# A change to a kernel

A Trainium2 kernel in Tile. Each change is traced through the code before it is run; then its result is given, and at the end why.

## The inputs

From the reference program:

~~~python
D_MODEL = 1024
BATCH = 1
SEQ = 256
DEPTH = 2
CHUNK = 64
Q_BLOCK = 128
N_HEADS = 4
HEAD_DIM = 128
BRANCH_W = N_HEADS * HEAD_DIM
RET_DK = HEAD_DIM
RET_DV = HEAD_DIM
GLA_DK = HEAD_DIM // 2
GLA_DV = HEAD_DIM
GLA_LOWRANK = 16
GLA_TAU = 16.0
FOX_D = HEAD_DIM
N_BRANCH = 3
D_FF = 2816
CONV_W = 3
ROPE_BASE = 10000.0
EPS = 1e-6
IN_SPLITS = (
    N_HEADS * RET_DK, N_HEADS * RET_DK, N_HEADS * RET_DV, N_HEADS * RET_DV,
    N_HEADS * GLA_DK, N_HEADS * GLA_DK, N_HEADS * GLA_DV, GLA_LOWRANK, N_HEADS * GLA_DV,
    N_HEADS * FOX_D, N_HEADS * FOX_D, N_HEADS * FOX_D, N_HEADS,
)
IN_W = sum(IN_SPLITS)
F32 = jnp.float32
DEPTH_2 = 4
N_MIXERS = 4
N_A = (DEPTH_2 + 3) // 4
N_B = (DEPTH_2 + 2) // 4
N_C = (DEPTH_2 + 1) // 4
N_D = DEPTH_2 // 4
A_HEADS = 4
A_DV = D_MODEL // A_HEADS
A_DK = A_DV // 2
A_CHUNK = 64
A_IN = 2 * A_HEADS * A_DK + 2 * A_HEADS * A_DV + 2 * A_HEADS
B_HEAD_DIM = 64
B_Q_HEADS = D_MODEL // B_HEAD_DIM
B_KV_HEADS = B_Q_HEADS // 8
def setup_inputs(seed=0):
    out = dict(first_inputs(seed))
    for name, value in second_inputs(seed + 1).items():
        if name != "x":
            out[name + "_2"] = value
    return out
def setup_inputs(seed=0):
    import zlib
    import numpy as np
    out = dict(_drawn_inputs(seed))
    spreads = {}
    factors = {'norm1_g': 5.105,
     'norm2_g': 5.948,
     'b_gla_a': 6.857,
     'b_fox_f': 7.097,
     'ret_norm_g': 8.0,
     'gla_norm_g': 8.0,
     'q_norm_g': 8.0,
     'k_norm_g': 8.0,
     'b_mg': 8.0,
     'b_conv': 8.0,
     'ada_b_2': 5.1,
     'mlstm_norm_2': 64.0,
     'swa_sinks_2': 8.0,
     'hgrn_lower_bounds_2': 5.799,
     'hgrn_norm_2': 8.0,
     'diff_norm_2': 87.958}
    for name, (base, spread) in spreads.items():
        noise = np.random.default_rng([zlib.crc32(name.encode()), seed]).standard_normal(out[name].shape)
        drawn = base * np.exp(spread * noise) if base else spread * noise
        out[name] = jnp.asarray(drawn.astype(out[name].dtype))
    for name, factor in factors.items():
        out[name] = (out[name] * factor).astype(out[name].dtype)
    return out
~~~

## The kernel

This version passes the check below. Parts that the changes do not touch are left out, as marked.

~~~python
import math
from contextlib import ExitStack
import numpy as np
import concourse.bass as bass
import concourse.tile as tile
from concourse import mybir
F32 = mybir.dt.float32
F32R = mybir.dt.float32r
BF16 = mybir.dt.bfloat16
I32 = mybir.dt.int32
AF = mybir.ActivationFunctionType
ALU = mybir.AluOpType
AX = mybir.AxisListType
PSUM = bass.MemoryType.PSUM
D = 1024
S = 256
# ... lines 17 to 19 left out
ALPHA = 8.0 ** 0.25
LAM_INIT = 0.8 - 0.6 * math.exp(-0.9)
# ... lines 22 to 27 stand in the diff
    OFFS.append(OFFS[-1] + _n)
(RQ, RK, RV, RG, GQ, GK, GV, GLR, GG, FQ, FK, FV, FFO) = OFFS[:13]
# ... lines 30 to 38 left out
def dense_specs():
    specs = []
    def add(name, kt, get, blocks):
        specs.append(dict(name=name, kt=kt, get=get, blocks=blocks))
    def tiles(name, kt, n, get, group=4):
        b = [(k, f * 128, 128) for k, f in group_order(kt, group)]
        b += [(k, f * 128, 128) for f in range(group, n) for k in range(kt)]
        add(name, kt, get, b)
        specs[-1].update(n=n, group=group)
    def chunks(name, get, lo, width, n=1):
        add(name, 8, get, [(k, lo + c * width, width) for c in range(n) for k in range(8)])
        specs[-1].update(n=n, width=width)
    def together(name, get, cs, step=1):
        add(name, 8, get, [(k, lo, w) for k0 in range(0, 8, step) for lo, w in cs for k in range(k0, k0 + step)])
        specs[-1].update(cs=cs, step=step)
    def pad(w, pieces, width=128):
        out = np.zeros((w.shape[0], width), w.dtype)
        for at, lo, n in pieces:
# ... lines 57 to 87 left out
    def ffn(i4):
        tiles(f"fi{i4}", 8, 2 * NF,
              lambda i: i["ffn_w_in_2"][i4].reshape(D, 2, NF, 128).transpose(0, 2, 1, 3).reshape(D, 2 * FF))
        tiles(f"fo{i4}", NF, 8, lambda i: i["ffn_w_out_2"][i4])
    tiles("ml_s", 8, 1, lambda i: pad(i["mlstm_w_in_2"][0], [(0, 3072, 4), (32, 3076, 4)]), 0)
    chunks("ml_v", lambda i: i["mlstm_w_in_2"][0], 1024, 512, 2)
    tiles("ml_qk", 8, 8,
          lambda i: i["mlstm_w_in_2"][0][:, :1024].reshape(D, 2, 4, 128).transpose(0, 2, 1, 3).reshape(D, 1024), 0)
# ... lines 96 to 104 stand in the diff
    tiles("hg_qf0", 8, 4, lambda i: qf(i)[:, :512])
    chunks("hg_v", lambda i: i["hgrn_w_in_2"][0], 2048, 512, 2)
    tiles("hg_qf1", 8, 12, lambda i: qf(i)[:, 512:], 0)
# ... lines 108 to 116 stand in the diff
    for s in specs:
        s["at"] = at
        s["cols"] = sum(w for _, _, w in s["blocks"])
# ... lines 120 to 128 left out
        for lo in range(0, cols, UNIT):
# ... lines 130 to 132 left out
ADA_ORDER = [(0, g * 8 + j) for j in range(8) for g in (1, 0)] + [
# ... lines 134 to 143 left out
def col_layout():
    names = []
    for l in range(2):
        names += [(f"n1{l}", 8), (f"n2{l}", 8), (f"ba{l}", 48), (f"rn{l}", 4), (f"gn{l}", 1),
                  (f"qn{l}", 1), (f"kn{l}", 1), (f"bmg{l}", 24), (f"cw{l}", 66), (f"cb{l}", 22),
# ... lines 149 to 155 stand in the diff
        at += w
    return off, at
def pack_cols(x):
    off, total = col_layout()
# ... lines 160 to 173 left out
        put(f"ba{2 + i}", x["ada_b_2"][i]); put(f"lg{i}", x["ln_g_2"][i]); put(f"lb{i}", x["ln_b_2"][i])
    put("mn", x["mlstm_norm_2"][0]); put("hn", x["hgrn_norm_2"][0]); put("dn", x["diff_norm_2"][0])
# ... lines 176 to 183 stand in the diff
def constants():
    p = np.arange(128)
    c = np.arange(128)
    tabs = {}
# ... lines 188 to 190 left out
    inv = np.float32(10000.0) ** (-np.arange(64, dtype=np.float32) / np.float32(64))
    ang = (t.astype(np.float32)[None, :] * inv[:, None].astype(np.float32)).astype(np.float64)
# ... lines 193 to 196 left out
    before = (j // 64) < (i // 64)
# ... lines 198 to 208 left out
    for L in (1, 2, 4, 8, 16):
# ... lines 210 to 216 stand in the diff
    off, at, out = {}, 0, []
    for n, v in tabs.items():
        off[n] = at
# ... lines 220 to 222 left out
class Kern:
    def __init__(self, ctx, tc, args, stop=None, tap=None):
        self.tc, self.nc, self.ctx = tc, tc.nc, ctx
# ... lines 226 to 230 left out
        self.ko, kc, _ = constants()
# ... lines 232 to 238 stand in the diff
        self.psd = ctx.enter_context(tc.tile_pool(name="psd", bufs=4, space=PSUM))
        self.psm = ctx.enter_context(tc.tile_pool(name="psm", bufs=4, space=PSUM))
        self.specs, _ = dense_specs()
        self.si = 0
        self.bg = list(range(len(ADA_ORDER)))
        self.credit = 0.0
        self.fill = []
# ... lines 246 to 249 left out
        self.masks = self.pc.tile([128, 512], BF16, name="masks")
        self.cb = self.pc.tile([128, D], F32, name="cb")
        self.X = [self.pc.tile([128, S], F32, name=f"X{f}") for f in range(8)]
# ... lines 253 to 266 stand in the diff
        self.mod = [self.pc.tile([128, 48], F32, name=f"mod{l}") for l in range(6)]
        self.junk = self.pc.tile([128, D], BF16, name="junk")
    def silu_c(self, b):
        for lo in (0, 512):
# ... lines 271 to 285 left out
    def k(self, name, n, lo=0):
        o = self.ko[name] + lo
        return self.const[:, o:o + n]
    def mask(self, name, n=128):
        o = {"ident": 0, "cmT": 128, "band": 256, "cm": 384}[name]
        return self.masks[:, o:o + n]
    def col(self, name, i=0, n=1):
        o = self.co[name] + i
        return self.cols[:, o:o + n]
    def t2(self, shape=(128, 512), dt=F32):
        t = self.p2.tile([128, 516], dt, tag="t2", name="t2")
        if len(shape) == 2:
            return t[:, :shape[1]]
        return t[:, :shape[1] * shape[2]].rearrange("p (a b) -> p a b", a=shape[1])
    def t1(self, shape=(128, S), dt=F32):
        return self.p1.tile(list(shape), dt, tag="t1", name="t1")
    def tt(self, shape):
        n = shape[1] if len(shape) == 2 else shape[1] * shape[2]
        if n >= 64:
            t = self.t1()[:, :n]
            return t if len(shape) == 2 else t.rearrange("p (a b) -> p a b", a=shape[1])
        return self.pt.tile(list(shape), F32, tag="n%d" % n, name="nr")
    def dps(self):
        return self.psd.tile([128, 512], F32, tag="d", name="dps")
    def mps(self):
        return self.psm.tile([128, 512], F32, tag="m", name="mps")
# ... lines 312 to 327 left out
        last = max(n for n, (a, j) in enumerate(ADA_ORDER) if a == l and j // 8 == g)
# ... lines 329 to 337 left out
    def modcols(self, l, g, add=0.0, f=0, n=8):
# ... lines 339 to 367 left out
        pos = self.cpos
# ... lines 369 to 375 left out
    def split(self, src, scale=None):
# ... lines 377 to 388 left out
        mm(pt, lhsT=h, rhs=x[:, 0], start=first, stop=False)
        mm(pt, lhsT=h, rhs=x[:, 1], start=False, stop=False)
        mm(pt, lhsT=low, rhs=x[:, 0], start=False, stop=last)
    def mm3n(self, pt, wb, x, sl, first, last):
        (h, low), mm = wb, self.nc.tensor.matmul
        mm(pt, lhsT=x[:, 0, sl], rhs=h, start=first, stop=False)
        mm(pt, lhsT=x[:, 0, sl], rhs=low, start=False, stop=False)
        mm(pt, lhsT=x[:, 1, sl], rhs=h, start=False, stop=last)
    def pinned(self):
        ctx = ExitStack()
# ... lines 399 to 401 left out
    def step(self, n=1):
        for _ in range(n):
            if self.fill:
                self.fill.pop(0)()
    def drain(self):
        while self.fill:
            self.step()
    def dense_tile(self, xs, kt, pump):
        pt = self.dps()[:, :S]
        for kk in range(kt):
# ... lines 412 to 414 left out
    def dense_T(self, name, xs, evac, pump=0.5):
        s = self.begin(name)
        n, kt, group = s["n"], s["kt"], s["group"]
        norm = xs if isinstance(xs, dict) else None
# ... lines 419 to 444 left out
        w, kt = s["width"], s["kt"]
# ... lines 446 to 457 left out
        for i, (_, w) in enumerate(s["cs"]):
            pts.append([(self.dps() if i < 2 else self.mps())[:, :w] for _ in range(2)])
        xs, step = [], s["step"]
# ... lines 461 to 467 left out
        for ev, pp in zip(evacs, pts):
# ... lines 469 to 495 left out
        self.nc.tensor.matmul(st, lhsT=self.mask("ident"), rhs=self.mask("cm", 1).to_broadcast([128, w]),
                              start=True, stop=False)
# ... lines 498 to 500 left out
        for th in range(2):
# ... lines 502 to 505 left out
        for th in range(2):
# ... lines 507 to 533 left out
    def factors(self, A, B, centred):
        nc = self.nc
        ab = self.pt.tile([128, 2, 8, 2], F32R, tag="ab", name="ab")
        for i, src in enumerate((A if centred else B, B)):
            sc = -1.0 if centred and i == 0 else 1.0
            nc.vector.tensor_scalar(out=ab[:, 0, :, i], in0=src, scalar1=sc, scalar2=None, op0=ALU.mult)
            nc.vector.scalar_tensor_tensor(out=ab[:, 1, :, i], in0=src, scalar=sc, in1=ab[:, 0, :, i].bitcast(F32),
                                           op0=ALU.mult, op1=ALU.subtract)
        return ab
# ... lines 543 to 571 left out
    def transposed(self, src, n=2):
        pt = self.mps()[:, :S]
        for th in range(2):
            self.nc.tensor.transpose(pt[:, th * 128:(th + 1) * 128], src(th), self.k("ident", 128))
        return pt
    def head_stats(self, po, nh):
        nc = self.nc
        ss = self.tt([128, 2 * nh])
        w = po[0].shape[1] // nh
        for th in range(2):
            for h in range(nh):
                self.act(out=self.junk[:, :w], in_=po[th][:, h * w:(h + 1) * w], func=AF.Square,
                                     accum_out=ss[:, th * nh + h:th * nh + h + 1])
        return ss
    def inv_rms(self, ss, n, w, eps):
        self.nc.gpsimd.tensor_scalar(out=ss, in0=ss, scalar1=1.0 / w, scalar2=eps, op0=ALU.mult, op1=ALU.add)
        return self.rsqrt_n(ss, n)
    def scaled(self, po, r, nh):
        out = []
        for th in range(2):
            t = self.t2([128, 512])
            w = 512 // nh
            self.nc.vector.tensor_tensor(
                out=t.rearrange("p (h w) -> p h w", h=nh), in0=po[th].rearrange("p (h w) -> p h w", h=nh),
                in1=r[:, th * nh:(th + 1) * nh].unsqueeze(2).to_broadcast([128, nh, w]), op=ALU.mult)
            out.append(t)
        return out
    def branch(self, on, nt, gcol, mul, at=None):
# ... lines 600 to 616 left out
    def act(self, **kw):
        return self.nc.scalar.activation(**kw)
    def copy_to(self, out, src, i=[0]):
        i[0] += 1
        if i[0] % 2:
            self.nc.scalar.copy(out, src)
        else:
            self.nc.vector.tensor_copy(out, src)
# ... lines 625 to 630 left out
    def rms_begin(self, l, g0, gname):
        A, B = self.modcols(l, g0 + 1, 1.0), self.modcols(l, g0)
        self.nc.vector.tensor_tensor(out=A, in0=A, in1=self.col(f"{gname}{l}", 0, 8), op=ALU.mult)
        return dict(A=A, B=B, ab=self.factors(A, B, False), st=self.stats(False), y=[], later=[])
# ... lines 635 to 640 left out
        def known():
            rs, _ = self.spread(r, False)
            return dict(fix=self.fixer(rs, None), after=[
                lambda f=f: self.modulated(self.X[f], norm["A"], norm["B"], f, rs) for f in range(8)])
        norm["known"] = known
        return norm
    def hybrid(self, l, norm, last):
# ... lines 648 to 697 left out
                    nc.tensor.transpose(pt[:, h * 128:(h + 1) * 128], t[:, h * 128:(h + 1) * 128], self.k("ident", 128))
# ... lines 699 to 774 left out
        pos = []
        sums = self.tt([128, 8])
# ... lines 777 to 788 left out
            nc.tensor.matmul(sp[:, n - 128:n], lhsT=self.mask("ident"), rhs=self.mask("cm"),
                             start=False, stop=True)
# ... lines 791 to 796 left out
                nc.tensor.transpose(tp[:, j * 128:(j + 1) * 128], p[:, j * 128:(j + 1) * 128], self.k("ident", 128))
# ... lines 798 to 807 left out
        fill = [lambda h=h, th=th: fox(h, th) for h in range(4) for th in range(2)] + [fox_out]
# ... lines 809 to 832 left out
        rq, _ = rotated(f"rq{l}", hx)
# ... lines 834 to 836 left out
        self.drain()
# ... lines 838 to 867 left out
        on = {}
# ... lines 869 to 887 left out
        sg, sr, bg, br = [], [], [], []
        self.fill = [lambda p=p: gla_state(p) for p in range(2)] + [lambda s=s: gla_out(s) for s in range(2)] + [
            lambda h=h: ret(h) for h in range(4)]
# ... lines 891 to 904 left out
        self.drain()
# ... lines 906 to 930 left out
        hid, keep = [], {}
# ... lines 932 to 949 left out
        nxt = None if last else self.rms_begin(l + 1, 0, "n1")
# ... lines 951 to 957 left out
    def first_layer(self, evacs):
# ... lines 959 to 964 left out
        rs, _ = self.spread(self.moments(st, False, 1e-6), False)
        B, A = self.mod[0][:, 0:8], self.mod[0][:, 8:16]
# ... lines 967 to 976 left out
    def first_modulated(self, l):
        nc = self.nc
        A, B = self.modcols(l, 1, 1.0), self.modcols(l, 0)
        out = []
        for f in range(8):
# ... lines 982 to 985 left out
            nc.scalar.copy(t[:, 0], hf)
            nc.vector.tensor_tensor(out=t[:, 1], in0=hf, in1=t[:, 0].bitcast(F32), op=ALU.subtract)
# ... lines 988 to 994 stand in the diff
        lg, lb = self.col(f"lg{i}", s * 8, 8), self.col(f"lb{i}", s * 8, 8)
        if nxt:
            nl, ng = nxt
            A, B = self.modcols(nl, ng + 1, 1.0), self.modcols(nl, ng)
            c4 = self.pt.tile([128, 32], F32, tag="c4", name="c4", bufs=2)
            cA, cB, aG, aB = (c4[:, q * 8:q * 8 + 8] for q in range(4))
            with self.pinned():
                nc.vector.tensor_tensor(out=cA, in0=lg, in1=A, op=ALU.mult)
                nc.vector.tensor_tensor(out=cB, in0=lb, in1=A, op=ALU.mult)
# ... lines 1004 to 1011 stand in the diff
        ns = self.t1()
        def two(ap):
            return ap.rearrange("p (a b) -> p a b", a=2)
        def evac(f, pt):
            nc.vector.scalar_tensor_tensor(out=z[f], in0=two(pt), scalar=G[:, f:f + 1], in1=two(self.X[f]),
                                           op0=ALU.mult, op1=ALU.add)
            if f == 0:
                sh = self.mps()[:, :S]
# ... lines 1020 to 1026 stand in the diff
        r = self.moments(st, True, 1e-5)
        def normal(f, rs, q):
            nc.vector.tensor_tensor(out=z[f], in0=z[f], in1=two(rs), op=ALU.mult)
            nc.vector.tensor_tensor(out=z[f], in0=z[f], in1=two(q), op=ALU.subtract)
        def tile(f, rs, q):
            normal(f, rs, q)
            t = self.t2([128, 2, S], F32R)
            u = self.t1()
            self.act(out=two(u), in_=z[f], func=AF.Identity, scale=cA[:, f:f + 1], bias=cB[:, f:f + 1])
            nc.scalar.copy(t[:, 0], u)
            nc.vector.tensor_tensor(out=t[:, 1], in0=u, in1=t[:, 0].bitcast(F32), op=ALU.subtract)
            return t
        def residual(f):
            self.act(out=two(self.X[f]), in_=z[f], func=AF.Identity, scale=aG[:, f:f + 1], bias=aB[:, f:f + 1])
        def known():
            rs, q = self.spread(r, True)
            return dict(fix=self.fixer(rs, q), after=[lambda f=f: tile(f, rs, q) for f in range(8)])
        if nxt is None:
            rs, q = self.spread(r, True)
            for f in range(8):
# ... lines 1047 to 1060 stand in the diff
            f, second = divmod(n, 2)
            if not second:
                keep[0] = self.silu(pt)
            else:
                u = keep[0]
# ... lines 1066 to 1072 stand in the diff
        rows, lf, t0 = self.t1(), self.t1(), self.t1()
        nc.vector.memset(rows, 0.0)
        irow, F, G, one = self.t1(), self.t1(), self.t1(), self.t1()
        nc.vector.memset(one[0:4], 1.0)
        bg = self.col("bg")
# ... lines 1078 to 1095 left out
        for th in range(2):
# ... lines 1097 to 1099 left out
        vn = [self.pv.tile([128, 4, 257], F32, tag="v", name="v") for _ in range(2)]
        for th in range(2):
# ... lines 1102 to 1110 left out
            nc.tensor.matmul(ep[:, 0:128], lhsT=self.mask("ident"), rhs=self.mask("cmT"), start=False, stop=True)
            nc.tensor.matmul(ep[:, 256:384], lhsT=ident[0:4, h:h + 1].to_broadcast([4, 128]), rhs=G[0:4, 128:256],
                             start=True, stop=False)
            nc.tensor.matmul(ep[:, 256:384], lhsT=self.mask("ident"), rhs=self.mask("cmT"), start=False, stop=True)
# ... lines 1115 to 1119 left out
        def head(h):
# ... lines 1121 to 1124 left out
            A = E[h]
# ... lines 1126 to 1159 left out
        def evac_o(f, pt):
# ... lines 1161 to 1165 left out
            ys.append(self.split(t, nw[:, f:f + 1]))
        self.dense_T("ml_o", hx, evac_o)
# ... lines 1168 to 1180 stand in the diff
        rest = 2 * math.pi
        for bits in (5, 12, 19, None):
            c = rest if bits is None else math.floor(rest * 2 ** bits) / 2 ** bits
# ... lines 1184 to 1199 stand in the diff
        for l in range(2):
            qg = self.pc.tile([128, 1], F32, name=f"qg{l}")
            nc.vector.tensor_scalar(out=qg, in0=self.col(f"qn{l}"), scalar1=128 ** -0.5, scalar2=None, op0=ALU.mult)
            hb = self.pc.tile([128, 24], F32, name=f"hb{l}")
# ... lines 1204 to 1211 stand in the diff
        nc = self.nc
        hl = self.col("hlb", 0, 32).rearrange("p (r f) -> p r f", r=4)
        e = self.pc.tile([128, 4, 8], F32, name="hge")
# ... lines 1215 to 1219 left out
        nc.vector.reciprocal(out=sm, in_=sm)
# ... lines 1221 to 1230 left out
        lm = self.pc.tile([128, 4], F32, name="lm")
        nc.vector.scalar_tensor_tensor(out=self.junk[:, 0:64], in0=lv[:, 0:64], scalar=1.0, in1=lv[:, 64:128],
                                       op0=ALU.mult, op1=ALU.mult, accum_out=lm[:, 0:1])
        nc.vector.scalar_tensor_tensor(out=self.junk[:, 0:64], in0=lv[:, 128:192], scalar=1.0, in1=lv[:, 192:256],
                                       op0=ALU.mult, op1=ALU.mult, accum_out=lm[:, 1:2])
        self.act(out=lm[:, 0:2], in_=lm[:, 0:2], func=AF.Exp)
        nc.vector.tensor_tensor(out=lm[:, 2:3], in0=lm[:, 1:2], in1=lm[:, 0:1], op=ALU.subtract)
# ... lines 1238 to 1352 stand in the diff
        ident = self.k("ident", 128)
# ... lines 1354 to 1357 left out
        tiles = {}
# ... lines 1359 to 1362 left out
        def evac(n, pt):
            h, second = divmod(n, 2)
# ... lines 1365 to 1472 left out
        vn = [self.pv.tile([128, D], F32, tag="v", name="v") for _ in range(2)]
        def evac_v(c, th, pt):
            nc.scalar.copy(vn[th][:, c * 512:(c + 1) * 512], pt)
        hx = self.dense_T("hg_qf0", norm, evac)
# ... lines 1477 to 1481 left out
        def evac_g(f, pt):
            sg = self.silu(pt)
            yt = self.transposed(lambda th: store[f // 4][th][:, (f % 4) * 128:(f % 4 + 1) * 128])
            z = self.t1()
            nc.vector.scalar_tensor_tensor(out=z, in0=yt, scalar=nw[:, f:f + 1], in1=sg, op0=ALU.mult, op1=ALU.mult)
# ... lines 1487 to 1569 stand in the diff
        stop = self.stop
        norm = None
        for l in range(2):
            norm = self.hybrid(l, norm, l == 1)
            if stop == f"h{l}":
                return self.finish()
        hx = self.first_modulated(2)
        for i, mixer in enumerate((self.mlstm, self.swa, self.hgrn, self.diff)):
            ys = mixer(hx)
            nxt = (2 + i, 3)
            last = stop == f"m{i}"
            hx = self.residual_norm(("ml_w", "sw_w", "hg_w", "df_w")[i], ys, i, 0, None if last else nxt)
# ... lines 1582 to 1588 stand in the diff
        for f in range(8):
            self.nc.sync.dma_start(out=self.out_d[:, f], in_=self.X[f])
def prepare(inputs):
    inputs = {k: np.asarray(v) for k, v in inputs.items()}
# ... lines 1593 to 1599 stand in the diff
        "ada": pack_ada(inputs),
        "w": pack_dense(inputs),
# ... lines 1602 to 1619 left out
~~~

## The check

Each version is built for the chip and then run in the instruction-level simulator with its race detector on. The run must end, and the outputs must be finite and agree with the reference within bounds. A version can fail by a data race, a semaphore race, a deadlock, NaN or inf, wrong values, a read of memory that it has not written, or a refusal by the build. The simulator fills memory that was never written with NaN and refuses most reads of bytes that still belong to an earlier tile. Tile gives a tile its slot at its first write; tiles of one tag take their slots in the order in which the code first writes them, while other ready work may be reordered; a deadlock over slots is found when the kernel is built. The race detector takes semaphore waits and drains, with what follows from them, as order. Queue order serves between TensorE's matmuls and transposes, except in the row-tile case below; on another engine it does not order a compute instruction's write after an earlier compute instruction's read, whatever the distance. It also counts as data races, when nothing orders them, two engines on one PSUM bank and 32-partition quadrant, reads included; two matmuls from different row tiles of one tiling mode into one bank and quadrant; and two Pool instructions in which different Q7 cores both read or both write the same 16 partitions, the cores being counted from each operand's start partition. A wait on an engine's compute instruction covers its earlier compute instructions. Most reads of SBUF or PSUM bytes last written under another tensor's name are refused, padding included.

## Change 1, to the kernel above

~~~diff
--- before.py
+++ after.py
@@ -22,6 +22,7 @@
 BIG = -1.0e30
 UNIT = 1024
 SPL = 1024
+HALVES = ((0, 0, 128), (1, 128, 256))
 SPLITS = (512, 512, 512, 512, 256, 256, 512, 16, 512, 512, 512, 512, 4)
 OFFS = [0]
 for _n in SPLITS:
@@ -96,9 +97,9 @@
     tiles("ml_o", 8, 8, lambda i: i["mlstm_w_in_2"][0][:, 2048:3072], 0)
     tiles("ml_w", 8, 8, lambda i: i["mlstm_w_out_2"][0])
     ffn(0)
-    together("sw_kq", lambda i: i["swa_w_in_2"][0], [(1024, 256), (0, 512)], 2)
-    chunks("sw_q", lambda i: i["swa_w_in_2"][0], 512, 512)
-    tiles("sw_w", 8, 8, lambda i: i["swa_w_out_2"][0])
+    pairs = [h * 64 + e for t in range(8) for h in (t, 8 + t) for e in range(64)]
+    tiles("sw_in", 8, 10, lambda i: i["swa_w_in_2"][0][:, list(range(1024, 1280)) + pairs])
+    tiles("sw_w", 8, 8, lambda i: i["swa_w_out_2"][0][pairs])
     ffn(1)
     def qf(i):
         return i["hgrn_w_in_2"][0][:, :2048].reshape(D, 2, 8, 128).transpose(0, 2, 1, 3).reshape(D, 2048)
@@ -108,9 +109,11 @@
     tiles("hg_g", 8, 8, lambda i: i["hgrn_w_in_2"][0][:, 3072:], 0)
     tiles("hg_w", 8, 8, lambda i: i["hgrn_w_out_2"][0])
     ffn(2)
-    together("df_k", lambda i: i["diff_w_in_2"][0], [(1024, 512), (1536, 512)])
+    def kq(i):
+        return i["diff_w_in_2"][0][:, :2048].reshape(D, 2, 8, 128)[:, ::-1].transpose(0, 2, 1, 3).reshape(D, 2048)
+    tiles("df_kq0", 8, 4, lambda i: kq(i)[:, :512])
     chunks("df_v", lambda i: i["diff_w_in_2"][0], 2048, 512, 2)
-    chunks("df_q", lambda i: i["diff_w_in_2"][0], 0, 512, 2)
+    tiles("df_kq1", 8, 12, lambda i: kq(i)[:, 512:], 0)
     tiles("df_w", 8, 8, lambda i: i["diff_w_out_2"][0])
     ffn(3)
     at = 0
@@ -149,7 +152,7 @@
                   (f"bf{l}", 1), (f"wa2{l}", 256)]
     for i in range(4):
         names += [(f"ba{2 + i}", 48), (f"lg{i}", 16), (f"lb{i}", 16)]
-    names += [("mn", 8), ("bg", 1), ("sink", 16), ("hlb", 32), ("hn", 8), ("dn", 1), ("lam", 256)]
+    names += [("mn", 8), ("bg", 1), ("sink", 32), ("hlb", 32), ("hn", 8), ("dn", 1), ("lam", 256)]
     at, off = 0, {}
     for n, w in names:
         off[n] = at
@@ -176,8 +179,8 @@
     put("hlb", x["hgrn_lower_bounds_2"])
     out[0:4, off["bg"]] = x["mlstm_b_gate_2"][0][:4]
     out[32:36, off["bg"]] = x["mlstm_b_gate_2"][0][4:]
-    out[:, off["sink"]:off["sink"] + 16] = np.broadcast_to(
-        np.asarray(x["swa_sinks_2"][0]).reshape(2, 4, 2).transpose(0, 2, 1).reshape(16), (128, 16))
+    out[:, off["sink"]:off["sink"] + 32] = np.broadcast_to(
+        np.repeat(np.asarray(x["swa_sinks_2"][0]).reshape(2, 8).T.reshape(16), 2), (128, 32))
     out[:, off["lam"]:off["lam"] + 256] = np.broadcast_to(
         np.asarray(x["diff_lambda_2"][0]).reshape(256), (128, 256))
     return out
@@ -210,7 +213,9 @@
         lv.append(((s32 // L) % 2 == 0) & (t32 // L == s32 // L + 1))
     tabs["hmask"] = np.concatenate([np.tile(m, (1, 2)) for m in lv], 1).astype(np.float64)
     inv8 = np.power(np.float32(500000.0), -np.arange(8, dtype=np.float32) * np.float32(2.0) / np.float32(16))
-    tabs["inv8"] = np.broadcast_to(inv8[None, :], (128, 8))
+    e64 = p % 64
+    rot = e64 < 16
+    tabs["rope"] = np.stack([np.where(rot, inv8[e64 % 8], 0.0), np.where(e64 < 8, -1.0, 1.0), rot, ~rot], 1)
     cm = np.where(c[None, :] > p[:, None], BIG, 0.0)
     masks = [np.eye(128), np.where(p[:, None] > c[None, :], BIG, 0.0), np.where(c[None, :] > p[:, None], 0.0, BIG), cm]
     tabs["masks"] = np.concatenate(masks, 1)
@@ -232,7 +237,7 @@
         self.pc = ctx.enter_context(tc.tile_pool(name="pc", bufs=1))
         self.pw = ctx.enter_context(tc.tile_pool(name="pw", bufs=10))
         self.ph = ctx.enter_context(tc.tile_pool(name="ph", bufs=5))
-        self.p2 = ctx.enter_context(tc.tile_pool(name="p2", bufs=31))
+        self.p2 = ctx.enter_context(tc.tile_pool(name="p2", bufs=30))
         self.p1 = ctx.enter_context(tc.tile_pool(name="p1", bufs=10))
         self.pv = ctx.enter_context(tc.tile_pool(name="pv", bufs=2))
         self.pt = ctx.enter_context(tc.tile_pool(name="pt", bufs=10))
@@ -253,14 +258,12 @@
         first = self.ko["upper"]
         self.silu_c(0)
         nc.scalar.dma_start(out=self.const[:, :first], in_=self.const_d[:, :first])
-        self.posi = self.pc.tile([128, 2], I32, name="posi")
         nc.scalar.dma_start(out=self.cols[:, :self.co["rn0"]], in_=self.cols_d[:, :self.co["rn0"]])
         mf = self.t2()
         nc.scalar.dma_start(out=mf, in_=self.const_d[:, nk:nk + 512])
         nc.scalar.copy(self.masks, mf)
         for f in range(8):
             nc.scalar.dma_start(out=self.X[f], in_=self.x_d[:, f])
-        nc.scalar.dma_start(out=self.posi, in_=self.pos_d)
         self.Z = [self.pc.tile([128, 2, 129], F32, name=f"Z{f}") for f in range(8)]
         for z in self.Z:
             nc.vector.memset(z[:, :, 128:129], 1.0)
@@ -988,7 +991,7 @@
             nc.scalar.mul(self.X[f], self.X[f], ALPHA)
             out.append(t)
         return out
-    def residual_norm(self, name, xs, i, s, nxt, defer=True):
+    def residual_norm(self, name, xs, i, s, nxt):
         nc = self.nc
         l = 2 + i
         G = self.modcols(l, 3 * s + 2, 1.0)
@@ -1004,8 +1007,7 @@
                 nc.vector.tensor_tensor(out=cB, in0=cB, in1=B, op=ALU.add)
                 for o, src in ((aG, lg), (aB, lb)):
                     nc.vector.tensor_scalar(out=o, in0=src, scalar1=ALPHA, scalar2=None, op0=ALU.mult)
-                if defer:
-                    ab = self.factors(cA, cB, True)
+                ab = self.factors(cA, cB, True)
         y = []
         z = [t[:, :, 0:128] for t in self.Z]
         st = self.stats(True)
@@ -1020,7 +1022,7 @@
                 nc.tensor.matmul(sh, lhsT=self.k("ones8", 128), rhs=z[f], start=True, stop=True)
                 nc.scalar.copy(ns, sh)
             nc.vector.tensor_tensor(out=z[f], in0=z[f], in1=two(ns), op=ALU.add)
-            if nxt and defer:
+            if nxt:
                 y.append(self.early(z[f], cA, f, ab))
             self.stat(st, f, self.Z[f])
         self.dense_T(name, xs, evac, 1.5 if s else 0)
@@ -1047,14 +1049,8 @@
                 normal(f, rs, q)
                 self.act(out=two(self.X[f]), in_=z[f], func=AF.Identity, scale=lg[:, f:f + 1], bias=lb[:, f:f + 1])
             return None
-        later = [lambda f=f: residual(f) for f in range(8)]
-        if defer:
-            return dict(y=y, known=known, later=later)
-        hx = [t() for t in known()["after"]]
-        for t in later:
-            t()
-        return hx
-    def ffn(self, i, hx, nxt, defer):
+        return dict(y=y, known=known, later=[lambda f=f: residual(f) for f in range(8)])
+    def ffn(self, i, hx, nxt):
         nc = self.nc
         hid, keep = [], {}
         def evac(n, pt):
@@ -1066,7 +1062,7 @@
                 nc.vector.tensor_tensor(out=u, in0=u, in1=pt, op=ALU.mult)
                 hid.append(self.split(u))
         self.dense_T(f"fi{i}", hx, evac, 0.4)
-        return self.residual_norm(f"fo{i}", hid, i, 1, nxt, defer)
+        return self.residual_norm(f"fo{i}", hid, i, 1, nxt)
     def mlstm(self, hx):
         nc = self.nc
         ident = self.k("ident", 128)
@@ -1168,13 +1164,12 @@
         return ys
     def rope_tables(self):
         nc = self.nc
-        pf = self.pc.tile([128, 2], F32, name="posf")
-        nc.vector.tensor_copy(pf, self.posi)
-        ang = self.pc.tile([128, 2, 8], F32, name="ang")
-        for th in range(2):
-            nc.vector.tensor_scalar(out=ang[:, th], in0=self.k("inv8", 8), scalar1=pf[:, th:th + 1], scalar2=None,
-                                    op0=ALU.mult)
-        q = self.pc.tile([128, 2, 8], F32, name="angq")
+        inv, sgn, rot, keep = (self.k("rope", 1, i) for i in range(4))
+        pi_ = self.t1(dt=I32)
+        nc.sync.dma_start(out=pi_, in_=self.pos_d.to_broadcast([128, S]))
+        ang, q, m = self.t1(), self.t1(), self.t1()
+        nc.vector.tensor_copy(ang, pi_)
+        nc.vector.tensor_scalar(out=ang, in0=ang, scalar1=inv, scalar2=None, op0=ALU.mult)
         magic = 12582912.0
         nc.vector.tensor_scalar(out=q, in0=ang, scalar1=1.0 / (2 * math.pi), scalar2=magic, op0=ALU.mult, op1=ALU.add)
         nc.vector.tensor_scalar(out=q, in0=q, scalar1=magic, scalar2=None, op0=ALU.subtract)
@@ -1184,16 +1179,16 @@
             rest -= c
             nc.vector.scalar_tensor_tensor(out=ang, in0=q, scalar=-c, in1=ang, op0=ALU.mult, op1=ALU.add)
         pi = 3.1415925
-        self.rsin = self.pc.tile([128, 2, 8], F32, name="rsin")
-        self.rcos = self.pc.tile([128, 2, 8], F32, name="rcos")
         nc.vector.tensor_scalar(out=q, in0=ang, scalar1=math.pi / 2, scalar2=None, op0=ALU.add)
-        m = self.pc.tile([128, 2, 8], F32, name="angm")
         nc.vector.tensor_scalar(out=m, in0=q, scalar1=math.pi, scalar2=-2 * math.pi, op0=ALU.is_gt, op1=ALU.mult)
         nc.vector.tensor_tensor(out=q, in0=q, in1=m, op=ALU.add)
-        for t in (ang, q):
+        self.rsin = self.pc.tile([128, S], F32, name="rsin")
+        self.rcos = self.pc.tile([128, S], F32, name="rcos")
+        for t, o in ((ang, self.rsin), (q, self.rcos)):
             nc.vector.tensor_scalar(out=t, in0=t, scalar1=-pi, scalar2=pi, op0=ALU.max, op1=ALU.min)
-        self.act(out=self.rsin, in_=ang, func=AF.Sin)
-        self.act(out=self.rcos, in_=q, func=AF.Sin)
+            self.act(out=o, in_=t, func=AF.Sin)
+        nc.vector.tensor_scalar(out=self.rsin, in0=self.rsin, scalar1=sgn, scalar2=None, op0=ALU.mult)
+        nc.vector.tensor_scalar(out=self.rcos, in0=self.rcos, scalar1=rot, scalar2=keep, op0=ALU.mult, op1=ALU.add)
     def tables(self):
         nc = self.nc
         self.qg, self.hb = [], []
@@ -1204,8 +1199,8 @@
             nc.vector.tensor_scalar(out=hb, in0=self.col(f"bmg{l}", 0, 24), scalar1=0.5, scalar2=None, op0=ALU.mult)
             self.qg.append(qg)
             self.hb.append(hb)
-        self.nsink = self.pc.tile([128, 16], F32, name="nsink")
-        nc.vector.tensor_scalar(out=self.nsink, in0=self.col("sink", 0, 16), scalar1=-1.0, scalar2=None, op0=ALU.mult)
+        self.nsink = self.pc.tile([128, 32], F32, name="nsink")
+        nc.vector.tensor_scalar(out=self.nsink, in0=self.col("sink", 0, 32), scalar1=-1.0, scalar2=None, op0=ALU.mult)
         self.mlnw = self.pc.tile([128, 8], F32, name="mlnw")
         nc.vector.tensor_scalar(out=self.mlnw, in0=self.col("mn", 0, 8), scalar1=0.5, scalar2=None, op0=ALU.mult)
     def exp_tables(self):
@@ -1238,115 +1233,83 @@
         nc.vector.tensor_scalar(out=lm[:, 2:3], in0=lm[:, 2:3], scalar1=-LAM_INIT, scalar2=None, op0=ALU.add)
         nc.vector.tensor_scalar(out=lm[:, 3:4], in0=self.col("dn"), scalar1=1.0 - LAM_INIT, scalar2=None, op0=ALU.mult)
         self.lam = lm
-    def rope(self, dst, src, th, nh):
-        nc = self.nc
-        nc.scalar.copy(dst[:, :, 16:64], src[:, :, 16:64])
-        cs = self.rcos[:, th].unsqueeze(1).to_broadcast([128, nh, 8])
-        sn = self.rsin[:, th].unsqueeze(1).to_broadcast([128, nh, 8])
-        a, b = self.tt([128, nh, 8]), self.tt([128, nh, 8])
-        x1, x2 = src[:, :, 0:8], src[:, :, 8:16]
-        nc.vector.tensor_tensor(out=a, in0=x1, in1=cs, op=ALU.mult)
-        nc.vector.tensor_tensor(out=b, in0=x2, in1=sn, op=ALU.mult)
-        nc.vector.tensor_tensor(out=dst[:, :, 0:8], in0=a, in1=b, op=ALU.subtract)
-        nc.vector.tensor_tensor(out=a, in0=x2, in1=cs, op=ALU.mult)
-        nc.vector.tensor_tensor(out=b, in0=x1, in1=sn, op=ALU.mult)
-        nc.vector.tensor_tensor(out=dst[:, :, 8:16], in0=a, in1=b, op=ALU.add)
-    def swa(self, hx):
+    def roped(self, pt):
+        nc = self.nc
+        t, u = self.t1(), self.t1()
+        nc.vector.stream_shuffle(t, pt, [(i + 8) % 16 if i < 16 else i for i in range(32)])
+        nc.vector.tensor_tensor(out=u, in0=pt, in1=self.rcos, op=ALU.mult)
+        nc.vector.tensor_tensor(out=t, in0=t, in1=self.rsin, op=ALU.mult)
+        nc.vector.tensor_tensor(out=u, in0=u, in1=t, op=ALU.add)
+        return u
+    def later(self, *pieces):
+        self.fill += pieces
+    def swa(self, norm):
         nc = self.nc
         ident = self.k("ident", 128)
-        vn, kn = [], []
-        def evac_kv(th, pt):
-            kt = self.t1()
-            k4 = kt.rearrange("p (g d w) -> p g d w", g=2, d=2)
-            self.rope(k4[:, :, 0], pt[:, 0:128].rearrange("p (g w) -> p g w", g=2), th, 2)
-            nc.vector.tensor_copy(k4[:, :, 1], k4[:, :, 0])
-            kn.append(kt)
-            v = self.tt([128, 128])
-            nc.scalar.copy(v, pt[:, 128:256])
-            vn.append(v)
-        kT = []
-        def keys():
-            for g in range(2):
-                t = self.t1()
-                nc.scalar.copy(t, self.transposed(lambda th: kn[th][:, g * 128:(g + 1) * 128]))
-                kT.append(t)
-        nsink = self.nsink
-        out = []
-        qn = {}
-        def group(c):
-            qT = [self.t2([128, 2, S]), self.t2([128, 2, S])]
-            for th in range(2):
-                pt = self.mps()
-                for p in range(4):
-                    nc.tensor.transpose(pt[:, p * 128:(p + 1) * 128], qn[c, th][:, p * 128:(p + 1) * 128], ident)
-                for x in range(2):
-                    self.copy_to(qT[x][:, :, th * 128:(th + 1) * 128],
-                                 pt[:, x * 256:(x + 1) * 256].rearrange("p (h w) -> p h w", h=2))
-            pos = [self.mps(), self.mps()]
-            sums, es = self.tt([128, 16]), self.tt([128, 16])
-            for th in range(2):
-                n = 128 * (th + 1)
-                per = 512 // n
+        kT, vn, out = [], [], [None] * 8
+        def scores(t, q, pp):
+            sp = [self.mps()[:, :384] for _ in range(2)]
+            for th, lo, n in HALVES:
+                mask = self.mask("band", 256) if th else self.mask("cm")
+                for s in range(2):
+                    nc.tensor.matmul(sp[s][:, lo:lo + n], lhsT=self.mask("ident"), rhs=mask, start=True, stop=False)
                 for s in range(2):
                     rows = slice(s * 64, s * 64 + 64)
-                    for p0 in range(0, 4, per):
-                        sp = self.dps()
-                        s3 = sp.rearrange("p (h w) -> p h w", h=per)
-                        mask = self.mask("cm") if th == 0 else self.mask("band", 256)
-                        nc.tensor.matmul(s3, lhsT=self.mask("ident"), rhs=mask.unsqueeze(1).to_broadcast([128, per, n]),
-                                         start=True, stop=False)
-                        for x in range(per):
-                            pr = p0 + x
-                            nc.tensor.matmul(sp[:, x * n:(x + 1) * n],
-                                             lhsT=qT[pr // 2][rows, pr % 2, th * 128:(th + 1) * 128],
-                                             rhs=kT[c][rows, 0:n], start=False, stop=(x == per - 1))
-                        nm = self.tt([128, per])
-                        nc.vector.tensor_reduce(out=nm, in_=s3, axis=AX.X, op=ALU.max, negate=True)
-                        hh, o0 = c * 8 + s * 4 + p0, th * 8 + s * 4 + p0
-                        nc.vector.scalar_tensor_tensor(out=nm, in0=nm, scalar=0.125, in1=nsink[:, hh:hh + per],
-                                                       op0=ALU.mult, op1=ALU.min)
-                        nc.vector.tensor_tensor(out=es[:, o0:o0 + per], in0=nm,
-                                                in1=self.col("sink", hh, per), op=ALU.add)
-                        pp = self.t2()
-                        for x in range(per):
-                            self.act(out=pp[:, x * n:(x + 1) * n], in_=sp[:, x * n:(x + 1) * n],
-                                                 func=AF.Exp, bias=nm[:, x:x + 1], scale=0.125,
-                                                 accum_out=sums[:, o0 + x:o0 + x + 1])
-                        tp = self.mps()
-                        for x in range(4):
-                            nc.tensor.transpose(tp[:, x * 128:(x + 1) * 128], pp[:, x * 128:(x + 1) * 128], ident)
-                        pT = self.t2()
-                        self.copy_to(pT, tp)
-                        for x in range(per):
-                            h = 2 * (p0 + x) + s
-                            for j in range(th + 1):
-                                nc.tensor.matmul(pos[th][:, h * 64:(h + 1) * 64],
-                                                 lhsT=pT[:, x * n + j * 128:x * n + (j + 1) * 128],
-                                                 rhs=vn[j][:, c * 64:(c + 1) * 64], start=(j == 0), stop=(j == th))
+                    nc.tensor.matmul(sp[s][:, lo:lo + n], lhsT=q[rows, th * 128:(th + 1) * 128], rhs=kT[0][rows, 0:n],
+                                     start=False, stop=True)
+            nm, es, sums = self.tt([128, 4]), self.tt([128, 4]), self.tt([128, 4])
+            for s in range(2):
+                for th, lo, n in HALVES:
+                    nc.vector.tensor_reduce(out=nm[:, 2 * s + th:2 * s + th + 1], in_=sp[s][:, lo:lo + n], axis=AX.X,
+                                            op=ALU.max, negate=True)
+            nc.vector.scalar_tensor_tensor(out=nm, in0=nm, scalar=0.125, in1=self.nsink[:, 4 * t:4 * t + 4],
+                                           op0=ALU.mult, op1=ALU.min)
+            nc.vector.tensor_tensor(out=es, in0=nm, in1=self.col("sink", 4 * t, 4), op=ALU.add)
+            for s in range(2):
+                p = self.t2([128, 384])
+                for th, lo, n in HALVES:
+                    i = 2 * s + th
+                    self.act(out=p[:, lo:lo + n], in_=sp[s][:, lo:lo + n], func=AF.Exp, bias=nm[:, i:i + 1], scale=0.125,
+                             accum_out=sums[:, i:i + 1])
+                pp.append(p)
             self.act(out=es, in_=es, func=AF.Exp)
             nc.vector.tensor_tensor(out=sums, in0=sums, in1=es, op=ALU.add)
-            r = self.tt([128, 16])
-            nc.vector.reciprocal(out=r, in_=sums)
-            on = []
-            for th in range(2):
-                t = self.t2()
-                nc.vector.tensor_tensor(
-                    out=t.rearrange("p (q s w) -> p q s w", q=4, s=2),
-                    in0=pos[th].rearrange("p (q s w) -> p q s w", q=4, s=2),
-                    in1=r[:, th * 8:(th + 1) * 8].rearrange("p (s q) -> p q s", s=2).unsqueeze(3).to_broadcast(
-                        [128, 4, 2, 64]), op=ALU.mult)
-                on.append(t)
-            out.extend(self.branch(on, 4, None, None))
-        def evac_q(c, th, pt):
-            t = self.t2()
-            self.rope(t.rearrange("p (h w) -> p h w", h=8), pt.rearrange("p (h w) -> p h w", h=8), th, 8)
-            qn[c, th] = t
-            if th:
-                if c == 0:
-                    keys()
-                group(c)
-        self.dense_together("sw_kq", lambda k: hx[k], [evac_kv, lambda th, pt: evac_q(0, th, pt)])
-        self.dense_N("sw_q", hx, lambda c, th, pt: evac_q(1, th, pt))
+            nc.vector.reciprocal(out=sums, in_=sums)
+            for s in range(2):
+                for th, lo, n in HALVES:
+                    self.act(out=pp[s][:, lo:lo + n], in_=pp[s][:, lo:lo + n], func=AF.Copy,
+                             scale=sums[:, 2 * s + th:2 * s + th + 1])
+        def values(t, pp):
+            po = self.mps()[:, :S]
+            for s in range(2):
+                tp = self.mps()[:, :384]
+                for j in range(3):
+                    nc.tensor.transpose(tp[:, j * 128:(j + 1) * 128], pp[s][:, j * 128:(j + 1) * 128], ident)
+                pT = self.t2([128, 384])
+                self.copy_to(pT, tp)
+                for th, lo, n in HALVES:
+                    for j in range(th + 1):
+                        nc.tensor.matmul(po[s * 64:s * 64 + 64, th * 128:(th + 1) * 128],
+                                         lhsT=vn[j][:, s * 64:(s + 1) * 64],
+                                         rhs=pT[:, lo + j * 128:lo + (j + 1) * 128], start=j == 0, stop=j == th)
+            out[t] = self.split(po)
+        def evac(f, pt):
+            if f == 0:
+                kT.append(self.roped(pt))
+            elif f == 1:
+                v = self.t1()
+                nc.scalar.copy(v, pt)
+                vt = self.transposed(lambda th: v[:, th * 128:(th + 1) * 128])
+                both = self.t1()
+                nc.scalar.copy(both, vt)
+                vn.extend([both[:, 0:128], both[:, 128:256]])
+            else:
+                q, t, pp = self.roped(pt), f - 2, []
+                self.later(lambda: scores(t, q, pp), lambda: values(t, pp))
+                if f > 3:
+                    self.step()
+        self.dense_T("sw_in", norm, evac)
+        self.drain()
         return out
     def hgrn(self, norm):
         nc = self.nc
@@ -1487,83 +1450,85 @@
             ys.append(self.split(z))
         self.dense_T("hg_g", hx, evac_g)
         return ys
-    def diff(self, hx):
+    def diff(self, norm):
         nc = self.nc
         ident = self.k("ident", 128)
         lm = self.lam
         vn = [self.pv.tile([128, D], F32, tag="v", name="v") for _ in range(2)]
-        kT = {}
-        tmp = {}
-        def to_T(src, c, dst):
+        out, kt, rest = [None] * 8, {}, []
+        def scores(h, q, pp):
+            sp = [self.mps()[:, :384] for _ in range(2)]
+            for th, lo, n in HALVES:
+                for c in range(2):
+                    rows = slice(c * 64, c * 64 + 64)
+                    nc.tensor.matmul(sp[c][:, lo:lo + n], lhsT=q[rows, th * 128:(th + 1) * 128], rhs=kt[h][rows, 0:n],
+                                     start=True, stop=False)
+                for c in range(2):
+                    nc.tensor.matmul(sp[c][:, lo + n - 128:lo + n], lhsT=self.mask("ident"), rhs=self.mask("cm"),
+                                     start=False, stop=True)
+            nm, sums = self.tt([128, 4]), self.tt([128, 4])
+            for c in range(2):
+                for th, lo, n in HALVES:
+                    nc.vector.tensor_reduce(out=nm[:, 2 * c + th:2 * c + th + 1], in_=sp[c][:, lo:lo + n], axis=AX.X,
+                                            op=ALU.max, negate=True)
+            nc.vector.tensor_scalar(out=nm, in0=nm, scalar1=0.125, scalar2=None, op0=ALU.mult)
+            p = [self.t2([128, 384]) for _ in range(2)]
+            for c in range(2):
+                for th, lo, n in HALVES:
+                    i = 2 * c + th
+                    self.act(out=p[c][:, lo:lo + n], in_=sp[c][:, lo:lo + n], func=AF.Exp, bias=nm[:, i:i + 1],
+                             scale=0.125, accum_out=sums[:, i:i + 1])
+            nc.vector.reciprocal(out=sums, in_=sums)
+            nc.vector.tensor_scalar(out=sums[:, 2:4], in0=sums[:, 2:4], scalar1=lm[:, 2:3], scalar2=None, op0=ALU.mult)
+            for th, lo, n in HALVES:
+                a, b = (x[:, lo:lo + n] for x in p)
+                self.act(out=b, in_=b, func=AF.Copy, scale=sums[:, 2 + th:3 + th])
+                nc.vector.scalar_tensor_tensor(out=a, in0=a, scalar=sums[:, th:th + 1], in1=b, op0=ALU.mult, op1=ALU.add)
+            pp.append(p[0])
+        def values(h, pp, o):
+            tp = self.mps()[:, :384]
+            for j in range(3):
+                nc.tensor.transpose(tp[:, j * 128:(j + 1) * 128], pp[0][:, j * 128:(j + 1) * 128], ident)
+            pT = self.t2([128, 384])
+            self.copy_to(pT, tp)
+            po = self.mps()[:, :S]
+            for th, lo, n in HALVES:
+                for j in range(th + 1):
+                    nc.tensor.matmul(po[:, th * 128:(th + 1) * 128], lhsT=pT[:, lo + j * 128:lo + (j + 1) * 128],
+                                     rhs=vn[j][:, h * 128:(h + 1) * 128], start=j == 0, stop=j == th)
+            ss = self.tt([128, 2])
             for th in range(2):
-                pt = self.mps()
-                for h in range(4):
-                    nc.tensor.transpose(pt[:, h * 128:(h + 1) * 128], src[th][:, h * 128:(h + 1) * 128], ident)
-                for x in range(2):
-                    if (c, x) not in dst:
-                        dst[c, x] = self.t2([128, 2, S])
-                    self.copy_to(dst[c, x][:, :, th * 128:(th + 1) * 128],
-                                 pt[:, x * 256:(x + 1) * 256].rearrange("p (h w) -> p h w", h=2))
-        def roped(c, th, pt, dst):
-            t = self.t2()
-            self.rope(t.rearrange("p (h w) -> p h w", h=8), pt.rearrange("p (h w) -> p h w", h=8), th, 8)
-            tmp[th] = t
-            if th:
-                to_T(tmp, c, dst)
-        self.dense_together("df_k", lambda k: hx[k], [lambda th, pt, c=c: roped(c, th, pt, kT) for c in range(2)])
+                self.act(out=self.junk[:, :128], in_=po[:, th * 128:(th + 1) * 128], func=AF.Square,
+                         accum_out=ss[:, th:th + 1])
+            r = self.inv_rms(ss, 2, 128, 1e-6)
+            t = self.t1()
+            for th in range(2):
+                self.act(out=t[:, th * 128:(th + 1) * 128], in_=po[:, th * 128:(th + 1) * 128], func=AF.Copy,
+                         scale=r[:, th:th + 1])
+            o.append(t)
+        def done(h, o):
+            out[h] = self.split(self.transposed(lambda th: o[0][:, th * 128:(th + 1) * 128]), lm[:, 3:4])
+        def evac(f, pt):
+            h, second = divmod(f, 2)
+            t = self.roped(pt)
+            if not second:
+                kt[h] = t
+            else:
+                pp, o = [], []
+                self.later(lambda: scores(h, t, pp))
+                rest.extend([lambda: values(h, pp, o), lambda: done(h, o)])
+                if h > 1:
+                    self.later(*rest)
+                    rest.clear()
         def evac_v(c, th, pt):
             nc.scalar.copy(vn[th][:, c * 512:(c + 1) * 512], pt)
+        hx = self.dense_T("df_kq0", norm, evac)
         self.dense_N("df_v", hx, evac_v)
-        qT, out = {}, []
-        def group(c):
-            pos = [self.mps(), self.mps()]
-            for hp in range(2):
-                q, kk = qT[c, hp], kT[c, hp]
-                for th in range(2):
-                    n = 128 * (th + 1)
-                    sums = self.tt([128, 4])
-                    pp = []
-                    for x in range(2):
-                        rows = slice(x * 64, x * 64 + 64)
-                        sp = self.dps()[:, :2 * n]
-                        s3 = sp.rearrange("p (c w) -> p c w", c=2)
-                        for y in range(2):
-                            nc.tensor.matmul(s3[:, y], lhsT=q[rows, y, th * 128:(th + 1) * 128],
-                                             rhs=kk[rows, y, 0:n], start=True, stop=False)
-                            nc.tensor.matmul(s3[:, y, n - 128:n], lhsT=self.mask("ident"), rhs=self.mask("cm"),
-                                             start=False, stop=True)
-                        nm = self.tt([128, 2])
-                        nc.vector.tensor_reduce(out=nm, in_=s3, axis=AX.X, op=ALU.max, negate=True)
-                        nc.vector.tensor_scalar(out=nm, in0=nm, scalar1=0.125, scalar2=None, op0=ALU.mult)
-                        p_ = self.t2([128, 2, n])
-                        for y in range(2):
-                            self.act(out=p_[:, y], in_=s3[:, y], func=AF.Exp, bias=nm[:, y:y + 1],
-                                                 scale=0.125, accum_out=sums[:, x * 2 + y:x * 2 + y + 1])
-                        pp.append(p_)
-                    r = self.tt([128, 4])
-                    nc.vector.reciprocal(out=r, in_=sums)
-                    nc.vector.tensor_scalar(out=r[:, 2:4], in0=r[:, 2:4], scalar1=lm[:, 2:3], scalar2=None, op0=ALU.mult)
-                    for y in range(2):
-                        h4 = hp * 2 + y
-                        h = c * 4 + h4
-                        self.act(out=pp[1][:, y], in_=pp[1][:, y], func=AF.Copy, scale=r[:, 2 + y:3 + y])
-                        nc.vector.scalar_tensor_tensor(out=pp[0][:, y], in0=pp[0][:, y], scalar=r[:, y:y + 1],
-                                                       in1=pp[1][:, y], op0=ALU.mult, op1=ALU.add)
-                        tp = self.mps()[:, :n]
-                        for j in range(th + 1):
-                            nc.tensor.transpose(tp[:, j * 128:(j + 1) * 128], pp[0][:, y, j * 128:(j + 1) * 128], ident)
-                        pT = self.t1()
-                        self.copy_to(pT[:, :n], tp)
-                        for j in range(th + 1):
-                            nc.tensor.matmul(pos[th][:, h4 * 128:(h4 + 1) * 128], lhsT=pT[:, j * 128:(j + 1) * 128],
-                                             rhs=vn[j][:, h * 128:(h + 1) * 128], start=(j == 0), stop=(j == th))
-            on = self.scaled(pos, self.inv_rms(self.head_stats(pos, 4), 8, 128, 1e-6), 4)
-            out.extend(self.branch(on, 4, lambda h: lm[:, 3:4], None))
-        def evac_q(c, th, pt):
-            roped(c, th, pt, qT)
-            if th:
-                group(c)
-        self.dense_N("df_q", hx, evac_q)
+        def more(f, pt):
+            evac(f + 4, pt)
+            self.step()
+        self.dense_T("df_kq1", hx, more)
+        self.drain()
         return out
     def run(self):
         nc = self.nc
@@ -1582,7 +1547,7 @@
             if last:
                 return self.finish()
             last = stop == f"f{i}" or i == 3
-            hx = self.ffn(i, hx, None if last else (3 + i, 0), i == 1)
+            hx = self.ffn(i, hx, None if last else (3 + i, 0))
             if last:
                 return self.finish()
     def finish(self):
@@ -1593,7 +1558,7 @@
     return {
         "x": np.ascontiguousarray(inputs["x"].reshape(S, 8, 128).transpose(2, 1, 0)),
         "c": np.concatenate([inputs["c"].reshape(1, D), inputs["c_2"].reshape(1, D)], 0),
-        "pos": np.ascontiguousarray(inputs["positions_2"].reshape(2, 128).T),
+        "pos": inputs["positions_2"].reshape(1, S),
         "cols": pack_cols(inputs),
         "const": constants()[1],
         "ret": constants()[2],
~~~

### Trace

1. Hunks in order.
 - `HALVES` gives (0,0,128) and (1,128,256).
 - Specs: `sw_in` (10 tiles), permuted `sw_w`, `df_kq0`, `df_kq1`.
 - `sink` goes from 16 to 32 columns; the table `inv8` (8 wide) becomes `rope` (4 wide).
 - `p2` goes from 31 to 30 slots; `posi` goes.
 - `defer` goes, so every mixer after an ffn receives a dict.
 - `rope_tables` uses four `t1` tiles and makes `rsin`, `rcos` [128,256] in `pc`.
 - `rope` becomes `roped`, and `later` appends to `fill`.
 - `swa` and `diff` are rewritten feature-major on tags `t1`, `t2`, `m`, `n4`, `n2`.
 - `pos` becomes [1,256].

2. Weight order and indices. Does the packed order match the use order? Specs run `sw_in`, `sw_w`, ffn, and `df_kq0`, `df_v`, `df_kq1`, `df_w`; the code calls them in that order. `sw_in` columns are 1024..1279 and then `pairs`, so tile 0 is K (two groups of 64), tile 1 is V, and tile 2+t holds head t on partitions 0-63 and head 8+t on 64-127. With 16 query heads over 2 KV heads, head t uses group 0 and head 8+t group 1, so `kT[0][rows, 0:n]` with `rows` from s pairs correctly. `out[t]` has the same row order and `swa_w_out_2[0][pairs]` permutes to match. `kq` reverses the axis of 2, so k of head h is tile 2h and q tile 2h+1, as `divmod(f, 2)` reads them.

3. Sinks. `reshape(2, 8).T.reshape(16)` puts head s*8+t at 2t+s; the repeat gives 4t+2s+th. `nm[:, 2 * s + th]` with `nsink[:, 4 * t:4 * t + 4]` agrees.

4. Rope. Could the 32-wide shuffle spoil partitions 32..47 of each head? The list swaps 0..7 with 8..15 in every 32-partition group. For e64 of 32..47, `inv` is 0, so sin is 0 and `rsin` is 0; `rcos` is cos*0+1. For e64=3 the result is x3*cos - x11*sin; for 11, x11*cos + x3*sin. The swap is its own inverse, so the list's direction is irrelevant. Partition 64+3 uses e64=3. The shuffle reads PSUM; the Trainium skill's Vector page lists STREAM_SHUFFLE with a PSUM operand at 1×. The products have at most one PSUM input each.

5. `rope_tables`. `pi_` is written by the DMA from a [1,256] source broadcast over partitions; a source may repeat. `ang` is written by the copy, `q` by the second tensor_scalar, `m` by the `is_gt`. All are written before being read. At most three `t1` tiles live at once. The `rope` columns sit where `inv8` sat, after `hmask` and before `masks`, so the load that covered one should cover the other; that load and the call site are left out.

6. Space. `rsin` and `rcos` add 2048 bytes, `sink` and `nsink` 64 each; one `p2` slot of 516*4 = 2064 bytes goes, as do `posi`, `posf` and five [2,8] tiles (336 bytes) and 16 bytes of const. The net is negative: 2176 - 2416.

7. PSUM bits in `swa` scores. `sp[s]` has a bank of its own. th=0: mask starts on columns 0:128, then scores add. th=1: mask starts on 128:384, clearing the bank's bits, but 0:128 is already complete. The scores then add where the mask set bits. Row tiles: s=0 (rows 0-63) and s=1 (rows 64-127) write different banks, and within a bank the only K=64 row tile is one s. The K=128 mask is another tiling mode. No collision.

8. `diff` scores. Each c starts 128:384 and the mask then adds at `lo + n - 128`, columns 256:384, whose bits are set. At th=0 it adds at 0:128. Sound, again with one bank per c.

9. `swa` values. `po[s * 64:s * 64 + 64]` with M=64: s=0 writes quadrants 0-1, s=1 quadrants 2-3. A start for s=1 clears only its own quadrants. Within s, th=0 finishes before th=1 starts. P^T slices: th=0 at column 0, th=1 at 128 and 256; `lo + j * 128` gives these. All 128 partitions of `po` are written before `split(po)`.

10. Are `t1` slots (10) enough in `diff`? Fill order is s0,s1,s2,v0,d0,v1,d1,v2,d2,s3,v3,d3 and so on, one step per tile from f=4. At f=5 (q2): s1. At f=7: v0. At f=11: v2. At f=13: s3, with k3,q3,k4,q4,k5,q5,k6 plus the two of `roped`, 9. At f=14: v3, making o of head 3. At f=15: k4..k7, q4..q6 are 7, o is 8, `t` and `u` make 10. Exactly ten. The shuffle's `t` frees after the add; d3 then holds nine, leaving one if `split` wants one. After that `drain` frees two per scores. No cycle here.

11. `t1` in `swa`. kT and `both` stay. At f=9: q3..q6 wait, plus `t`, `u`: 8. At f=3, kT, both, q0, q1 and temporaries still fit. `v` bodies stay in `both`; `vn` are its slices.

12. `t2`: hx 8, outs up to 8, at most three pending p[0], and two transients, below 30. `m`: two score banks, or po and tp; `po` is first written after the first tp. Four suffice.

13. `n4` in `swa` takes three per call and `diff` two; both die within the call except nothing outlives it. Closures: `t, q, pp` and `h, t, pp, o` are locals of each `evac` call; `later(*rest)` copies before `clear`.

14. Does `split` accept PSUM? `split(po)` and `split(self.transposed(...), lm[:, 3:4])` have PSUM sources; earlier printed calls give SBUF. The body is left out; a Pool operation there would be refused. The printed sibling in `first_modulated` uses scalar and vector.

15. Maths of `diff`: `sums[:, 2:4]` times `lm[:, 2:3]` (minus lambda), b scaled, a*sums+b. `done` transposes back, and `lm[:, 3:4]` is per feature. With the last `nxt` None, `ab` and `early` are both skipped.

16. Weighing: no printed line yields a fault. The riskiest new access is the tenth `t1` slot at f=15, closed by `u = in0 + t` releasing `t` before d3's work. Unseen `split` and `dense_T` remain as doubt. The forecast is a pass.

Verdict before the run: it passes the check (chance of passing: 75 in 100).

### Result

The version passed the check.

## Why change 1 passed

A near version read memory that it had not written, or went out of bounds:

~~~text
RuntimeError: Attempt to read data for sbuf tensor v_24311 (id: 3300) accessed memory that's potentially conflicting with
  - v_19508 (line 1436, 
~~~

From that version to this one:

~~~diff
--- before.py
+++ after.py
@@ -1456,5 +1456,5 @@
         lm = self.lam
         vn = [self.pv.tile([128, D], F32, tag="v", name="v") for _ in range(2)]
-        out, kt = [None] * 8, {}
+        out, kt, rest = [None] * 8, {}, []
         def scores(h, q, pp):
             sp = [self.mps()[:, :384] for _ in range(2)]
@@ -1516,5 +1516,9 @@
             else:
                 pp, o = [], []
-                self.later(lambda: scores(h, t, pp), lambda: values(h, pp, o), lambda: done(h, o))
+                self.later(lambda: scores(h, t, pp))
+                rest.extend([lambda: values(h, pp, o), lambda: done(h, o)])
+                if h > 1:
+                    self.later(*rest)
+                    rest.clear()
         def evac_v(c, th, pt):
             nc.scalar.copy(vn[th][:, c * 512:(c + 1) * 512], pt)
~~~

The risky place is `vn` in `diff`. Its two `pv` slots are filled only by `evac_v`, during `self.dense_N("df_v", hx, evac_v)`, and `values` reads them with `rhs=vn[j][:, h * 128:(h + 1) * 128]`. The first four tiles, `df_kq0`, come before that.

In the near version those tiles put `values` and `done` of heads 0 and 1 straight into `fill`. Its message refuses a read of `v_24311` because of `v_19508`, an earlier tile of that name; counted by the diff offsets, its creating line is the `vn` line of `hgrn`. So a `values` ran before its `vn` was written. Some left-out code in or under `dense_T` or `dense_N` must therefore pop `fill` before `more` does; likely it was head 0.

Here `rest.extend(...)` holds these closures back, and `if h > 1:` first hands them over at head 2, tile 5. That tile is reached only through `more`, after `df_v` has been written whole. Before then the only closures of `diff` that `fill` can hold are the two `scores`, which read `q` and `kt`, not `vn`. The deciding rule, stated by the check, is that most reads of bytes still belonging to an earlier tile are refused.

On a chip. No chip run of this version is shown, and a pass in the simulator leaves that open.

The trace in hindsight. The forecast was right, but no step closed the place where the near version broke: `vn` of `diff` was never traced from `evac_v` to `values`. Step 13 noted "`later(*rest)` copies before `clear`" without asking why `rest` exists, and step 16 ranked a `t1` slot as the riskiest access.

Step 10 is false in "one step per tile from f=4": the near version's message shows `fill` being popped before `df_v` was complete, outside `more`. Its order of entries is right, but its tally by tile, "Exactly ten" included, rests on a schedule that does not hold. Step 11's count at f=9 also takes the printed `step()` calls for the whole schedule, so it is unproven.

Steps 5 and 14 rested on left-out lines; the pass settles for the simulator that the table load and the bodies of `split` and `dense_T` serve, and that the slots suffice.

To carry over. When work is queued as closures that other code pops, check that each closure's inputs are written, in code order, before the closure is popped. Do not infer when it runs from the printed `step()` calls alone.
